# A change to a kernel

A Trainium2 kernel in Tile. Each change is traced through the code before it is run; then its result is given, and at the end why.

## The inputs

From the reference program:

~~~python
D_MODEL = 1024
BATCH = 1
SEQ = 512
DEPTH = 1
N_META = 16
HEAD_DIM = 64
SWA_Q_HEADS = D_MODEL // (2 * HEAD_DIM)
SWA_KV_HEADS = max(SWA_Q_HEADS // 4, 1)
SWA_GROUP = SWA_Q_HEADS // SWA_KV_HEADS
FOX_HEADS = D_MODEL // (2 * HEAD_DIM)
SWA_Q_W = SWA_Q_HEADS * HEAD_DIM
SWA_KV_W = SWA_KV_HEADS * HEAD_DIM
FOX_W = FOX_HEADS * HEAD_DIM
D_MIX = SWA_Q_W + FOX_W
OFF_QA = SWA_Q_W
OFF_KA = OFF_QA + SWA_KV_W
OFF_VA = OFF_KA + SWA_KV_W
OFF_QB = OFF_VA + FOX_W
OFF_KB = OFF_QB + FOX_W
OFF_VB = OFF_KB + FOX_W
D_PROJ = OFF_VB + FOX_HEADS
WINDOW = 128
BLOCK = 128
N_BUCKETS = 32
MAX_DISTANCE = 128
D_FF = -(-8 * D_MODEL // (3 * 256)) * 256
EPS = 1e-6
NEG_INF = -1e30
DEPTH_2 = 2
CONF_WIDTH = 512
CONF_KERNEL = 31
SC_WIDTH = 512
SC_KERNEL = 3
MLA_HEADS = 8
QK_NOPE = 64
QK_ROPE = 32
V_HEAD = 64
Q_LORA = 384
KV_LORA = 256
MLA_WIDTH = MLA_HEADS * V_HEAD
ROPE_THETA = 10000.0
Q_BLOCK = 128
N_BRANCH = 3
LN_EPS = 1e-5
RMS_EPS = 1e-6
ADA_SCALE = 0.5
def setup_inputs(seed=0):
    out = dict(first_inputs(seed))
    for name, value in second_inputs(seed + 1).items():
        if name != "x":
            out[name + "_2"] = value
    return out
def setup_inputs(seed=0):
    import zlib
    import numpy as np
    out = dict(_drawn_inputs(seed))
    spreads = {}
    factors = {'sinks': 8.0,
     'b_ada_2': 4.742,
     'conv_a_w_2': 3.335,
     'conv_a_b_2': 8.0,
     'ln_a_g_2': 8.0,
     'ln_a_b_2': 8.0,
     'w_a_out_2': 3.112,
     'q_norm_g_2': 8.0,
     'kv_norm_g_2': 8.0,
     'w_uq_2': 8.0,
     'w_ukv_2': 5.327,
     'w_c_out_2': 5.282}
    for name, (base, spread) in spreads.items():
        noise = np.random.default_rng([zlib.crc32(name.encode()), seed]).standard_normal(out[name].shape)
        drawn = base * np.exp(spread * noise) if base else spread * noise
        out[name] = __import__('jax').numpy.asarray(drawn.astype(out[name].dtype))
    for name, factor in factors.items():
        out[name] = (out[name] * factor).astype(out[name].dtype)
    return out
~~~

## The kernel

This version passes the check below. Parts that the changes do not touch are left out, as marked.

~~~python
from contextlib import ExitStack, nullcontext
import numpy as np
import concourse.bass as bass
import concourse.tile as tile
from concourse import mybir
from concourse._compat import with_exitstack
F32 = mybir.dt.float32
F32R = mybir.dt.float32r
BF16 = mybir.dt.bfloat16
I32 = mybir.dt.int32
AF = mybir.ActivationFunctionType
ALU = mybir.AluOpType
# ... lines 13 to 15 left out
P = 128
D = 1024
S = 512
NM = 16
L = S + NM
NB = S // P
# ... lines 22 to 31 left out
RATE_M = 3
class Cols:
    def __init__(self, parts):
        self.parts = [z.rearrange("p (k c) -> p k c", k=4) for z in parts]
    def __getitem__(self, key):
        return self.parts[key[1] // 4][:, key[1] % 4]
class Kern:
    def __init__(self, ctx, tc, t, out):
        self.tc, self.nc, self.t, self.out = tc, tc.nc, t, out
        ep = lambda **k: ctx.enter_context(tc.tile_pool(**k))
        self.const = ep(name="const", bufs=1)
        self.wp = ep(name="wp", bufs=3)
# ... lines 44 to 50 stand in the diff
        self.mmp = ep(name="mmp", bufs=4, space=PSUM)
        self.spp = ep(name="spp", bufs=3, space=PSUM)
        self.pvp = ep(name="pvp", bufs=1, space=PSUM)
        self.dram = ep(name="dram", bufs=1, space=DRAM)
        self.n = 0
        self.bg = []
        self.rate = 0
        self.ahead = AHEAD
        self.lat_w = []
    def early(self, offset):
        return nullcontext() if offset is None else self.tc.high_priority(offset=offset)
    def nm(self, s):
        self.n += 1
        return f"{s}_{self.n}"
    def slab(self, dt=F32, name="a"):
        return self.ap.tile([P, SL], dt, tag="a", name=self.nm(name))
    def tmp(self, dt=F32, name="f"):
        return self.fp.tile([P, SL], dt, tag="f", name=self.nm(name))
    def lrow(self, dt=F32, name="L"):
# ... lines 70 to 75 stand in the diff
        return self.qp.tile([P, 512], BF16, tag="junk", name=self.nm("junk"))[:, :n]
    def row(self, name="row"):
        return self.rowp.tile([P, D], F32, tag="row", name=self.nm(name))
    def small(self, n=8, dt=F32, name="sm"):
        return self.smp.tile([P, 8], dt, tag="sm", name=self.nm(name))[:, :n]
    def mm(self, name="mm"):
        return self.mmp.tile([P, 512], F32, tag="mm", name=self.nm(name))
    def sps(self, name="s"):
        return self.spp.tile([P, 512], F32, tag="s", name=self.nm(name))
    def pvs(self, name="pv"):
        return self.pvp.tile([P, 512], F32, tag="pv", name=self.nm(name))
    def cst(self, shape, dt=F32, name="c"):
# ... lines 88 to 91 left out
        mm(ps, lhsT=wh, rhs=xh, start=start, stop=False)
        mm(ps, lhsT=wh, rhs=xl, start=False, stop=False)
        mm(ps, lhsT=wl, rhs=xh, start=False, stop=stop)
    def wload(self, parts, n):
        nc = self.nc
        with self.tc.high_priority(offset=self.ahead):
# ... lines 98 to 102 left out
            nc.scalar.copy(hi[:, :n], raw[:, :n])
            nc.vector.tensor_tensor(lo[:, :n], raw[:, :n], hi[:, :n].bitcast(F32), op=ALU.subtract)
        return hi, lo
    def wrows(self, src):
        nc = self.nc
        with self.tc.high_priority(offset=self.ahead):
# ... lines 109 to 112 left out
            for c in range(2):
                sl = slice(c * 512, (c + 1) * 512)
                h, l = self.slab(F32R, "wrh")[:, :512], self.slab(F32R, "wrl")[:, :512]
                nc.scalar.copy(h, raw[:, sl])
                nc.vector.tensor_tensor(l, raw[:, sl], h.bitcast(F32), op=ALU.subtract)
# ... lines 118 to 129 left out
    def split(self, hi, lo, src, scale=None):
        nc = self.nc
        if scale is None:
            nc.scalar.copy(hi, src)
            nc.vector.tensor_tensor(lo, src, hi.bitcast(F32), op=ALU.subtract)
        else:
            nc.scalar.activation(hi, src, AF.Copy, scale=scale)
            nc.vector.scalar_tensor_tensor(lo, src, scale, hi.bitcast(F32), op0=ALU.mult, op1=ALU.subtract)
# ... lines 138 to 147 left out
            nc.vector.tensor_tensor(u, y, y, op=ALU.mult)
            nc.vector.tensor_tensor(u, u, b, op=ALU.mult)
        stt(y2, u, 1.5, y, op0=ALU.add, op1=ALU.mult)
        return y2
    def rms_cols(self, ss, n, width, eps):
        v = self.small(n, F32, "rv")[:ss.shape[0]]
        self.nc.vector.tensor_scalar(v, ss, 1.0 / width, eps, op0=ALU.mult, op1=ALU.add)
        return self.rsqrt(v, n)
    def bcast_row(self, dst, src, parts=P, eng=None):
        n = src.shape[-1]
        (eng or self.nc.sync).dma_start(dst, bass.AP(src.tensor, src.offset, [[0, parts], [1, n]]))
    def step(self, k=1):
# ... lines 160 to 173 stand in the diff
                credit -= 1.0
        for f in fillers:
            f()
    def setup(self):
        nc, t = self.nc, self.t
        self.xr = []
        def xload(b):
            r = self.row("x") if b < 3 else self.lrow(F32, "x")[:, :D]
            nc.sync.dma_start(r, t["x"][0, b * P:(b + 1) * P, :])
            self.xr.append(r)
        self.ones_r = self.cst([P, P], F32R, "ones")
        self.ones = self.ones_r.bitcast(F32)
        nc.gpsimd.memset(self.ones, 1.0)
        self.hot = self.ones_r.unsqueeze(1).to_broadcast([P, 4, P])
# ... lines 188 to 191 left out
        self.ident = self.cst([P, P], F32, "ident")
# ... lines 193 to 197 left out
        nc.sync.dma_start(raw[:NM, :D], t["meta_tokens"])
        for i, nme in enumerate(("ln_pre_mix", "ln_pre_ffn", "c_2")):
            nc.sync.dma_start(raw[32 + i:33 + i, :D], t[nme])
        nc.sync.dma_start(self.ident, t["cmat"][:, :P])
        self.meta = raw[:NM, :D]
# ... lines 203 to 210 left out
        ps = self.pvs("vps")
        for k in range(KD):
            nc.tensor.transpose(ps[:, 4 * k:4 * k + 3], raw[32:35, k * P:(k + 1) * P], self.ident[32:35, 32:35])
# ... lines 214 to 216 left out
    def squares(self, src, a, b, dve=False):
# ... lines 218 to 232 left out
    def start(self):
# ... lines 234 to 240 left out
        self.squares(mr, v[:NM, 0:1], v[:NM, 3:4], dve=True)
# ... lines 242 to 248 left out
        nc.scalar.activation(mr, mr, AF.Copy, scale=r[:NM, 0:1])
# ... lines 250 to 254 left out
        with self.tc.high_priority(offset=50):
            self.to_feat(xr[:2], hi, lo, NM, self.g_mix, self.mm)
# ... lines 257 to 260 left out
        self.to_feat(xr[2:], hi, lo, NM + 256, self.g_mix, self.sps)
        self.xr = self.meta = None
    def warm(self, n):
        ps = self.pvs("warm")
        for i in range(n):
            self.nc.tensor.matmul(ps, lhsT=self.ones_r, rhs=self.hot, start=True, stop=True)
    def meta_feat(self, m):
        nc = self.nc
        ps = self.pvs("mT")
        for k in range(KD):
            nc.tensor.transpose(ps[:, k * NM:(k + 1) * NM], m[:, k * P:(k + 1) * P], self.ident[:NM, :NM])
        km = lambda z: z[:, :KD * NM].rearrange("p (k m) -> p k m", m=NM)
        mt, mhi, mlo = km(self.quarter("pm")), km(self.slab(F32R, "mhi")), km(self.slab(F32R, "mlo"))
        nc.vector.tensor_tensor(mt, km(ps), self.g_mix.unsqueeze(2).to_broadcast([P, KD, NM]), op=ALU.mult)
        self.split(mhi, mlo, mt)
        for k in range(KD):
            for z, src in zip(self.hn[k], (mhi, mlo)):
                nc.gpsimd.tensor_copy(z[:, :NM], src[:, k].bitcast(F32))
        self.mhl = mhi, mlo
    def meta_rep(self):
# ... lines 281 to 283 left out
        for half in range(2):
            pr = []
            for src in (mhi, mlo):
                z = self.slab(F32R, "hnm")
                nc.gpsimd.tensor_copy(z[:, :512].rearrange("p (k r m) -> p k r m", k=4, r=8),
                                      src[:, half * 4:half * 4 + 4].bitcast(F32).unsqueeze(2).to_broadcast([P, 4, 8, NM]))
                pr.append(z)
            self.hnm.append(pr)
    def swa_bias(self):
# ... lines 293 to 296 left out
        for h in range(2):
            ps = self.sps("E")
            nc.tensor.matmul(ps[:8, :264], lhsT=rb[:33, :8], rhs=oh[:33, h * 264:(h + 1) * 264], start=True, stop=True)
            nc.scalar.copy(E[:8, h * 264:(h + 1) * 264], ps[:8, :264])
# ... lines 301 to 308 left out
        Hm = self.quarter("pm")
        nc.sync.dma_start(Hm.rearrange("p (h m) -> p h m", h=8), quad(385, 8, NM))
        self.bias = []
        for g in range(4):
# ... lines 313 to 317 left out
            nc.vector.tensor_scalar(B[:, :, :NM], r31[:, 2 * g:2 * g + 2].unsqueeze(2).to_broadcast([P, 2, NM]), -1.0, None, op0=ALU.mult)
            nc.scalar.copy(B[:, :, NM:272], w)
            nc.scalar.copy(B[:, :, 272:288], Hm[:, 2 * g * NM:2 * (g + 1) * NM].rearrange("p (h m) -> p h m", h=2)[:, :, ::-1])
            nc.scalar.copy(B[:, :, 288:416], w[:, :, P:])
# ... lines 322 to 341 left out
    def proj_swa(self):
# ... lines 343 to 346 left out
        for h in range(2):
            if h == 1:
                self.k_half(1)
            for w, ps in zip(wq, qps):
                for k in range(KD):
                    self.mm3(ps[:, h * 256:(h + 1) * 256], (w[0][:, k], w[1][:, k]), self.hnr(k, NM + h * 256, NM + (h + 1) * 256), k == 0, k == KD - 1)
        kps = self.kps
        kf = self.slab(F32, "kaf")
        for ps, (a, b) in zip(kps, self.HALVES):
            nc.scalar.copy(kf[:, a:b], ps[:, :b - a])
        self.ka = []
        for b in range(NB):
# ... lines 359 to 361 left out
            w0 = NM if b == 0 else NM + (b - 1) * P
            for (d0, s0, m) in ((0, 0, NM), (NM, w0, n - NM)):
                nc.vector.tensor_copy(hi[:, d0:d0 + m], kf[:, s0:s0 + m])
                nc.vector.tensor_tensor(lo[:, d0:d0 + m], kf[:, s0:s0 + m], hi[:, d0:d0 + m].bitcast(F32), op=ALU.subtract)
# ... lines 366 to 368 left out
            self.qa.append(self.proj_q(*self.q_load(i)))
    def proj_q(self, hi, lo):
        ps = self.mm("q")
        for k in range(KD):
            self.mm3(ps, (hi[:, k], lo[:, k]), self.hnr(k, NM, L), k == 0, k == KD - 1)
        return self.q_out(ps)
    def q_out(self, ps):
        qh, ql = self.slab(F32R, "qh"), self.slab(F32R, "ql")
        self.split(qh[:, :512], ql[:, :512], ps, scale=-0.125)
        return qh, ql
    def proj_v(self):
        nc, t = self.nc, self.t
# ... lines 381 to 387 stand in the diff
        nc.vector.tensor_copy(self.identb, self.ident)
        nc.vector.tensor_copy(self.maskb, self.mk)
        mbA, mbF = self.slab(F32, "mbd"), self.slab(F32, "mbd")
        nc.sync.dma_start(mbA[:, :512], t["mbd"][:, :512])
        nc.sync.dma_start(mbF[:, :512], t["mbd"][:, 512:])
        fl = self.cst([P, 5, 8], F32, "fl")
        ws = {}
        def load(half):
            ws[half] = []
            for k0, kn in ((0, 3), (3, 3), (6, 2)):
                v = lambda r, kn=kn: r[:, :kn * 324].rearrange("p (k c) -> p k c", k=kn)
                src = lambda c0, n: w_in[k0 * P:(k0 + kn) * P, c0:c0 + n].rearrange("(k p) c -> p k c", p=P)
                if half == 0:
                    parts = [((lambda r, v=v: v(r)[:, :, :P]), src(640, P)),
                             ((lambda r, v=v: v(r)[:, :, P:324]), src(1792, 196))]
                else:
                    parts = [((lambda r, v=v: v(r)), src(1988, 324))]
                hi, lo = self.wload(parts, kn * 324)
# ... lines 406 to 411 stand in the diff
            ps = self.mm("v")
            for k in range(KD):
                if tb < 4:
                    xh, xl = self.hnr(k, NM + tb * P, NM + (tb + 1) * P)
                else:
                    xh, xl = (z[:, (k % 4) * P:(k % 4 + 1) * P] for z in self.hnm[k // 4])
                wh, wl = ws[half][k]
                o = ps[:, :324]
                nc.tensor.matmul(o, lhsT=xh, rhs=wh, start=(k == 0), stop=False)
                nc.tensor.matmul(o, lhsT=xh, rhs=wl, start=False, stop=False)
                nc.tensor.matmul(o, lhsT=xl, rhs=wh, start=False, stop=(k == KD - 1))
            if half == 0:
                if tb < 4:
                    nc.scalar.copy(self.va[:, tb * P:(tb + 1) * P], ps[:, :P])
                    nc.scalar.copy(self.vb[tb][:, :196], ps[:, P:324])
                else:
# ... lines 428 to 440 stand in the diff
        return [lambda tb=tb: prod(1, tb) for tb in range(5)]
    def forget(self):
        nc, t = self.nc, self.t
        fl = self.fl
        fv = lambda z: z[:, :40].rearrange("p (b h) -> p b h", b=5)
        bf = self.small(8, F32, "bf")
        self.bcast_row(bf, t["b_forget"][0])
        f, a = fv(self.quarter("pm")), fv(self.quarter("pm"))
        nc.vector.tensor_tensor(f, fl, bf.unsqueeze(1).to_broadcast([P, 5, 8]), op=ALU.add)
        nc.vector.scalar_tensor_tensor(a, f, -1.0, f, op0=ALU.mult, op1=ALU.max)
        nc.scalar.activation(a, a, AF.Exp, scale=-1.0)
        nc.scalar.activation(a, a, AF.Ln, bias=1.0)
        ls = fv(self.quarter("pmT"))
        nc.vector.scalar_tensor_tensor(ls, f, 0.0, a, op0=ALU.min, op1=ALU.subtract)
        self.ls = ls
    def forget_sums(self):
        nc, ls = self.nc, self.ls
        cum = self.slab(F32, "cum")
        ps = self.mm("cumm")
        nc.tensor.matmul(ps[:8, :NM], lhsT=ls[:NM, 4], rhs=self.tri[:NM, :NM], start=True, stop=True)
        nc.vector.tensor_copy(cum[:8, :NM], ps[:8, :NM])
        ps = self.mm("cum")
        for b in range(NB):
            o = ps[:8, b * P:(b + 1) * P]
            nc.tensor.matmul(o, lhsT=ls[:NM, 4], rhs=self.ones[:NM], start=True, stop=False)
# ... lines 466 to 468 left out
        nc.vector.tensor_copy(cum[:8, NM:L], ps[:8])
# ... lines 470 to 472 left out
        nc.vector.tensor_tensor(x[32:40, :L], cum[:8, :L], x[:8, :L].bitcast(F32), op=ALU.subtract)
        self.cb = [None] * 8
    def forget_rows(self, i):
        nc = self.nc
        sel = self.tmp(F32R, "sel")
        s3 = sel[:, :256].rearrange("p (h c) -> p h c", h=2)
        nc.gpsimd.memset(sel[:40, :256].bitcast(F32), 0.0)
        for p0 in (0, 32):
            nc.vector.tensor_copy(s3[p0:p0 + 8], self.ident[p0:p0 + 8, p0 + 2 * i:p0 + 2 * i + 2].unsqueeze(2).to_broadcast([8, 2, P]))
        for h in range(2):
            c = self.cb[2 * i + h] = self.slab(F32, "cb")
            for z in range(2):
                ps = self.mm("cb")
                sl = slice(z * 264, (z + 1) * 264)
                nc.tensor.matmul(ps[:, :264], lhsT=sel[:40, h * P:(h + 1) * P], rhs=self.xcum[:40, sl], start=True, stop=True)
                nc.scalar.copy(c[:, sl], ps[:, :264])
    def fox_k(self, i):
        st = {}
        def half(a, b):
            if a == 0:
                st["w"] = self.wcols(self.t["w_in"][0], 1280 + i * P, P)
                self.kb.append((self.slab(F32R, "kh"), self.slab(F32R, "kl")))
            (wh, wl), (kh, kl) = st["w"], self.kb[i]
# ... lines 496 to 504 left out
    def swa(self, mix, fillers):
        nc = self.nc
        st = {}
        def first(b, ih):
            n = 144 if b == 0 else 272
            if ih == 0:
                st[b, "pm"] = self.quarter("pm")
            kh, kl = self.ka[b]
            pa = [slice(64 * half, 64 * half + 64) for half in range(2)]
            tk = slice(b * P, (b + 1) * P)
            Lt = self.lrow().rearrange("p (u k) -> p u k", u=4)
            mn = self.small(8, F32, "mn")
            for ii in range(2):
                i = 2 * ih + ii
                qh, ql = self.qa[i]
                ps = [self.sps("s") for _ in range(2)]
                for q, k in ((qh, kh), (qh, kl), (ql, kh)):
                    for half in range(2):
                        nc.tensor.matmul(ps[half][:, :n], lhsT=q[pa[half], tk], rhs=k[pa[half]],
                                         start=(q is qh and k is kh), stop=(q is ql))
                for half in range(2):
                    h, u = i + 4 * half, 2 * half + ii
                    bias = self.bias[h][:, 272:416] if b == 0 else self.bias[h][:, :272]
                    nc.vector.tensor_tensor_reduce(Lt[:, u, :n], ps[half][:, :n], bias, 1.0, self.nsink[:, h:h + 1], ALU.add, ALU.min, mn[:, u:u + 1])
                    self.probs(Lt[:, u, :n], mn[:, u:u + 1], mn[:, 4 + u:5 + u])
            es = self.small(4, F32, "es")
            nc.vector.tensor_tensor(es.rearrange("p (h i) -> p h i", h=2), mn[:, :4].rearrange("p (h i) -> p h i", h=2),
                                    self.nsink.rearrange("p (h i) -> p h i", h=2)[:, :, 2 * ih:2 * ih + 2], op=ALU.subtract)
            nc.scalar.activation(es, es, AF.Exp)
            nc.vector.tensor_tensor(es, es, mn[:, 4:8], op=ALU.add)
            rd = self.small(4, F32, "rd")
            nc.vector.reciprocal(rd, es)
            pm = st[b, "pm"].rearrange("p (i h m) -> p h i m", i=4, h=2)
            for half in range(2):
                nc.vector.tensor_tensor(pm[:, half, 2 * ih:2 * ih + 2], Lt[:, 2 * half:2 * half + 2, :NM],
                                        rd[:, 2 * half:2 * half + 2].unsqueeze(2).to_broadcast([P, 2, NM]), op=ALU.mult)
            for u in range(4):
                nc.vector.tensor_scalar(Lt[:, u, NM:n], Lt[:, u, NM:n], rd[:, u:u + 1], None, op0=ALU.mult)
            st[b, ih] = Lt
        def second(b, ih):
            if ih == 0:
                st[b, "pv"] = self.pvs()
            pv, pr = st[b, "pv"], st.pop((b, ih))
            npc = 1 if b == 0 else 2
            pT = []
            for j in range(npc):
                tp = self.sps("pT")
                for u in range(4):
                    nc.tensor.transpose(tp[:, u * P:(u + 1) * P], pr[:, u, NM + j * P:NM + (j + 1) * P], self.ident)
                pT.append(self.ptile())
                nc.scalar.copy(pT[j], tp)
            for j in range(npc):
                vt = b - npc + 1 + j
                for half in range(2):
                    nc.tensor.matmul(pv[64 * half:64 * half + 64, ih * 256:(ih + 1) * 256],
                                     lhsT=self.va[:, vt * P + 64 * half:vt * P + 64 * half + 64],
                                     rhs=pT[j][:, half * 256:(half + 1) * 256], start=(ih == 0 and j == 0), stop=False)
            if ih == 1:
                self.meta_pv(pv, st.pop((b, "pm")), self.vmA)
                mix[b] = self.mix_split(pv)
        g = [(b, ih) for b in range(NB) for ih in range(2)]
        self.pipeline([lambda a=a: first(*a) for a in g], [lambda a=a: second(*a) for a in g], fillers)
    def meta_pv(self, pv, pm, vm):
        nc = self.nc
        tp = self.sps("pTm")
        nc.tensor.transpose(tp[:, :P], pm, self.ident)
        pT = self.quarter("pmT")
        nc.scalar.copy(pT, tp[:, :P])
        for i in range(4):
            nc.tensor.matmul(pv[:, i * P:(i + 1) * P], lhsT=vm[:, i * P:(i + 1) * P], rhs=pT, start=False, stop=(i == 3))
    def mix_split(self, pv):
        hi, lo = self.slab(F32R, "mxh"), self.slab(F32R, "mxl")
        self.split(hi[:, :512], lo[:, :512], pv)
        return hi, lo
    def fox(self, mix, fillers):
        nc = self.nc
        st = {}
        def first(i, b):
            n = NM + (b + 1) * P
            if b == 0:
                st[i, "pm"] = self.quarter("pm")
            cuts = [(0, n)] if n <= 512 else [(0, 264), (264, n)]
            (qh, ql), (kh, kl) = self.qb[i], self.kb[i]
            tk = slice(b * P, (b + 1) * P)
            Lt = self.lrow().rearrange("p (i k) -> p i k", i=2)
            mn = self.small(8, F32, "mn")
            pa = [slice(64 * half, 64 * half + 64) for half in range(2)]
            for ci, (c0, c1) in enumerate(cuts):
                last = ci == len(cuts) - 1
                ps = [self.sps("s") for _ in range(2)]
                for q, k, end in ((qh, kh, False), (qh, kl, False), (ql, kh, not last)):
                    for half in range(2):
                        nc.tensor.matmul(ps[half][:, :c1 - c0], lhsT=q[pa[half], tk], rhs=k[pa[half], c0:c1], start=(q is qh and k is kh), stop=end)
                for half in range(2):
                    if last:
                        nc.tensor.matmul(ps[half][:, c1 - c0 - P:c1 - c0], lhsT=self.identb, rhs=self.maskb, start=False, stop=True)
                    nc.vector.tensor_tensor_reduce(Lt[:, half, c0:c1], ps[half][:, :c1 - c0], self.cb[2 * i + half][:, c0:c1], 1.0,
                                                   BIG if ci == 0 else mn[:, 4 + half:5 + half], ALU.add, ALU.min,
                                                   mn[:, half:half + 1] if last else mn[:, 4 + half:5 + half])
            for half in range(2):
                self.probs(Lt[:, half, :n], mn[:, half:half + 1], mn[:, 2 + half:3 + half])
            rd = self.small(2, F32, "rd")
            nc.vector.reciprocal(rd, mn[:, 2:4])
            nc.vector.tensor_tensor(st[i, "pm"][:, 32 * b:32 * b + 32].rearrange("p (h m) -> p h m", h=2), Lt[:, :, :NM],
                                    rd.unsqueeze(2).to_broadcast([P, 2, NM]), op=ALU.mult)
            for half in range(2):
# ... lines 611 to 648 stand in the diff
        nc = self.nc
        ps, ws = {}, []
        def prod(k, b, w, cs=(0, 1)):
            xh, xl = acts(k, b)
            for c in cs:
                o = ps[b][c]
                nc.tensor.matmul(o, lhsT=xh, rhs=w[0][c], start=(k == 0), stop=False)
                nc.tensor.matmul(o, lhsT=xh, rhs=w[1][c], start=False, stop=False)
                nc.tensor.matmul(o, lhsT=xl, rhs=w[0][c], start=False, stop=(k == kt - 1))
        def step(k):
            if k == 0:
                for n, b in enumerate(blocks):
# ... lines 661 to 671 left out
        def close(bs):
            with self.early(URGENT if tail else 0):
                post({b: ps.pop(b) for b in bs})
# ... lines 675 to 683 left out
    def add_rms(self, xs, g, ps):
# ... lines 685 to 687 left out
        for j, x in enumerate(xs):
            for c, p in enumerate(ps[j]):
                sl = slice(c * 512, (c + 1) * 512)
                y = self.tmp(name="yr")[:, :512]
                nc.vector.scalar_tensor_tensor(y, p, r[:, j:j + 1], g[c][:, :512], op0=ALU.mult, op1=ALU.mult)
                nc.vector.tensor_tensor(x[:, sl], x[:, sl], y, op=ALU.add)
    def to_feat(self, rows, hi, lo, c0, scale, bank, bias=None):
# ... lines 695 to 697 left out
        for kk in range(0, KD, g):
            ps = bank("fT")
            for u in range(g):
                for j in range(n):
                    nc.tensor.transpose(ps[:, (n * u + j) * P:(n * u + j + 1) * P], rows[j][:, (kk + u) * P:(kk + u + 1) * P], self.ident)
            todo = []
            for u in range(g):
# ... lines 705 to 708 left out
                if bias is None:
                    nc.scalar.activation(h, src, AF.Identity, scale=s, bias=0.0)
                    todo.append(lambda l=l, src=src, s=s, h=h: nc.vector.scalar_tensor_tensor(
                        l, src, s, h.bitcast(F32), op0=ALU.mult, op1=ALU.subtract))
                else:
                    v = self.tmp(name="uv")[:, :w]
                    nc.scalar.activation(v, src, AF.Identity, scale=s, bias=bias[:, k:k + 1])
                    nc.scalar.copy(h, v)
                    todo.append(lambda l=l, v=v, h=h: nc.vector.tensor_tensor(l, v, h.bitcast(F32), op=ALU.subtract))
            for f in todo:
                f()
    def first_block(self, finish):
# ... lines 721 to 759 left out
        def feat(blocks, bank):
            with self.early(EARLY["f"][max(blocks[0] - 1, 0)]):
                self.to_feat([rows.pop(b) for b in blocks], *self.hn2, blocks[0] * P, self.g_ffn, bank)
# ... lines 763 to 765 left out
        pb = self.tokmm(acts, wrow, KD, (2, 3), post, [self.sps] * 3 + [self.pvs], tail=3)
# ... lines 767 to 772 left out
        self.kb = self.qb = self.cb = self.vb = None
        self.ffn(h_d, finish, pb, feat, kept, keep)
    def ffn(self, h_d, finish, before, feat, ws, keep):
# ... lines 776 to 783 left out
        def fin(pg, pu):
# ... lines 785 to 789 left out
            s = self.tmp(name="silu")[:, :S]
# ... lines 791 to 804 left out
        for w, ps in zip(ws, pss):
# ... lines 806 to 838 left out
        pb = self.tokmm(acts, wrow, KF, (2, 3), post, [self.sps] * 3 + [self.pvs], tail=3)
# ... lines 840 to 854 left out
    def lp_rows(self, src):
        g = [self.ptile("bc") for _ in range(2)]
# ... lines 857 to 885 left out
    def layer_consts(self, l):
        nc, t = self.nc, self.t
        r = self.tmp(name="lrows")
        nc.gpsimd.memset(r[:39, :512], 0.0)
        for src, r0, n, w in ((t["conv_a_w_2"][l], 0, 31, 512), (t["conv_b_w_2"][l], 31, 3, 512),
                              (t["conv_a_b_2"][l:l + 1], 34, 1, 512), (t["ln_a_g_2"][l:l + 1], 35, 1, 512),
                              (t["ln_a_b_2"][l:l + 1], 36, 1, 512), (t["q_norm_g_2"][l:l + 1], 37, 1, 384),
                              (t["kv_norm_g_2"][l:l + 1], 38, 1, 256)):
            nc.sync.dma_start(r[r0:r0 + n, :w], src)
        ps = self.pvs("lc")
        for c in range(4):
            nc.tensor.transpose(ps[:, c * 40:c * 40 + 39], r[:39, c * P:(c + 1) * P], self.ident[:39, :39])
# ... lines 898 to 912 left out
    def ada(self, l):
# ... lines 914 to 917 left out
        st = {}
        def init(third):
            st[third] = acc = self.row("acc")
            nc.gpsimd.memset(acc, 0.0)
            nc.sync.dma_start(acc[0:1, :], t["b_ada_2"][l:l + 1, third * D:(third + 1) * D])
        def add(third, k):
            w = self.lrow(F32, "wada")[:, :D]
            nc.sync.dma_start(w, t["w_ada_2"][l, k * P:(k + 1) * P, third * D:(third + 1) * D])
            nc.vector.scalar_tensor_tensor(st[third], w, self.cact[:, k:k + 1], st[third], op0=ALU.mult, op1=ALU.add)
        def total(third):
            acc, g = st.pop(third), self.row("arow")
            for c in range(2):
                sl = slice(c * 512, (c + 1) * 512)
                hi, lo = self.tmp(F32R, "ach")[:, :512], self.tmp(F32R, "acl")[:, :512]
                self.split(hi, lo, acc[:, sl])
                ps = self.pvs("ada")
                for z in (hi, lo):
                    nc.tensor.matmul(ps[0:1], lhsT=self.ones_r[:, 0:1], rhs=z, start=(z is hi), stop=(z is lo))
                nc.scalar.copy(g[0:1, sl], ps[0:1])
            nc.sync.dma_start(gd[third], g[0:1, :])
        def turn(third):
            g = self.quarter("pm")
            nc.sync.dma_start(g[:KD], gd[third].rearrange("a (k p) -> (a k) p", p=P))
            ps = self.pvs("adac")
            nc.tensor.transpose(ps[:, :KD], g[:KD], self.ident[:KD, :KD])
            nc.vector.tensor_scalar(cols[:, third], ps[:, :KD], float(third), None, op0=ALU.add)
        q = []
        for third in range(3):
            q.append(lambda third=third: init(third))
            for k in range(KD):
                q.append(lambda third=third, k=k: add(third, k))
                if third:
                    if k == 2:
                        q.append(lambda third=third: total(third - 1))
                    if k == 6:
                        q.append(lambda third=third: turn(third - 1))
        q.append(lambda: total(2))
        self.bg += q
    def colsum(self, ps, c0, src):
        for b in range(NB):
            self.nc.tensor.matmul(ps[:, c0 + b:c0 + b + 1], lhsT=src[:, b * P:(b + 1) * P], rhs=self.ones[:, 0:1], start=True, stop=True)
    def allsum(self, src):
        hi, lo = self.tmp(F32R, "ash")[:, :S], self.tmp(F32R, "asl")[:, :S]
        self.split(hi, lo, src)
        ps = self.sps("as")
# ... lines 963 to 965 left out
    def spread(self, cols, d):
        self.nc.vector.tensor_tensor(d.rearrange("p (b c) -> p b c", b=NB), cols.unsqueeze(2).to_broadcast([P, NB, P]),
                                     self.ident.unsqueeze(1).to_broadcast([P, NB, P]), op=ALU.mult)
# ... lines 969 to 979 left out
    def tanh_half(self, src, name="th"):
        o = self.tmp(name=name)[:, :src.shape[-1]]
        self.nc.scalar.activation(o, src, AF.Tanh, scale=0.5)
# ... lines 983 to 999 left out
        for w, ps in zip(self.lat_w, self.lat):
            self.proj(w, 0, 256, P, ps)
    def layer(self, l, finish, xd):
# ... lines 1003 to 1007 left out
        for w, ps in zip(self.lat_w, self.lat):
# ... lines 1009 to 1011 left out
        lat.append(self.proj(self.lat_load(w_in, 5), m=96, ps=self.lat_bank("lat")))
        raw, sq = [], []
        for i in range(5):
            r = self.slab(F32, "latr")[:, :S]
            s = self.slab(F32, "lsq")[:, :S]
            nc.scalar.copy(r, lat[i])
# ... lines 1018 to 1022 left out
        def lat_stats():
            for a, b in ((0, 1), (0, 2), (3, 4)):
                tt(sq[a], sq[a], sq[b], op=ALU.add)
            ps = self.pvs("ls")
# ... lines 1027 to 1074 left out
        K = []
# ... lines 1076 to 1088 left out
        V = []
        for b in range(NB):
            ps = self.mm("V")
            bl = slice(b * P, (b + 1) * P)
# ... lines 1093 to 1097 left out
            v = self.slab(F32, "V")[:, :S]
            nc.scalar.copy(v, ps)
            V.append(v)
# ... lines 1101 to 1104 left out
        def uq(i):
# ... lines 1106 to 1126 left out
            else:
                rr = rope_next.pop()
# ... lines 1129 to 1137 left out
        def b1(i):
            px = self.proj(self.wcols(w_in, 1536 + i * P, P))
            bt["x"] = self.tmp(name="xb")[:, :S]
            nc.scalar.copy(bt["x"], px)
        def b2(i):
            pg = self.proj(self.wcols(w_in, 2560 + i * P, P))
            pb = self.tmp(name="pb")
# ... lines 1145 to 1163 left out
        for i in range(4):
            g = [lambda i=i, f=f: f(i) for f in (cgate, b1, b2, b3, b4)]
# ... lines 1166 to 1169 left out
        self.mla(Q, K, V, cg, oc, fill)
        V = ql = None
# ... lines 1172 to 1174 left out
        def ytile(w, jj, z):
            ps = self.mm("yt")
            cs = slice(jj * P, (jj + 1) * P)
# ... lines 1178 to 1208 left out
        M = self.allsum(s[0])
# ... lines 1210 to 1220 left out
        ps = self.pvs("lv")
# ... lines 1222 to 1226 left out
        for c in range(4):
            v = conv[c]
            tt(v, v, R, op=ALU.mult)
            th = self.tmp(name="lth")[:, :S]
# ... lines 1231 to 1248 left out
        def post(ps):
            n = len(ps)
            st = self.smp.tile([P, n, 2, 6], F32, tag=f"bn{n}", bufs=2, name=self.nm("bn"))
            mv = self.small(2 * n, F32, "mv").rearrange("p (b i) -> p b i", i=2)
            v = self.small(n, F32, "lv")
            for j, b in enumerate(ps):
                xr = rows[b] = self.lrow(F32, "xr")[:, :D] if b == 3 else self.row("xr")
                nc.sync.dma_start(xr, xd[b * P:(b + 1) * P, :])
                for c, p in enumerate(ps[b]):
                    sl = slice(c * 512, (c + 1) * 512)
                    z = self.tmp(name="z")[:, :512]
                    tt(z, p, gb[0][c], op=ALU.mult)
                    stt(xr[:, sl], xr[:, sl], float(np.float32(4.0 ** 0.25)), z, op0=ALU.mult, op1=ALU.add)
                    nc.vector.bn_stats(st[:, j, c], xr[:, sl])
                nc.vector.bn_aggr(mv[:, j], st[:, j].rearrange("p c s -> p (c s)"))
            ts(v, mv[:, :, 1], 1e-5, None, op0=ALU.add)
            r = self.rsqrt(v, n)
            for j, b in enumerate(ps):
                for c in range(2):
                    x = rows[b][:, c * 512:(c + 1) * 512]
                    stt(x, x, mv[:, j, 0:1], gb[1][c], op0=ALU.subtract, op1=ALU.mult)
# ... lines 1270 to 1278 left out
        p0 = self.tokmm(acts, wrow, KD, (0, 1), post, [self.sps] * 3 + [self.pvs])
        for j in range(KD):
# ... lines 1281 to 1283 left out
            y = self.tmp(name="ya")[:, :S]
# ... lines 1285 to 1290 left out
            if j:
                p0.pop(0)()
        p0.pop(0)()
        m = ga = af = None
        for src in (self.adav[l][2][0], t["ln_g_2"][l], t["ln_b_2"][l]):
# ... lines 1296 to 1325 left out
    def rope_parts(self, ps, n):
        nc = self.nc
        a, b = self.tmp(name="ra"), self.tmp(name="rb")
# ... lines 1329 to 1337 left out
    def mla(self, Q, K, V, cg, oc, fillers):
        nc = self.nc
        st = {}
        def first(i, b):
            n = (b + 1) * P
            tk = slice(b * P, n)
            Lt = self.lrow().rearrange("p (h k) -> p h k", h=2)
            mn = self.small(4, F32, "mn")
            for half in range(2):
                kr = 128 if half else 96
                (qh, ql), (kh, kl) = Q[i][half], K[i][half]
                ps = self.sps("s")
                nc.tensor.matmul(ps[:, :n], lhsT=qh[:kr, tk], rhs=kh[:kr, :n], start=True, stop=False)
                nc.tensor.matmul(ps[:, :n], lhsT=qh[:kr, tk], rhs=kl[:kr, :n], start=False, stop=False)
                nc.tensor.matmul(ps[:, :n], lhsT=ql[:kr, tk], rhs=kh[:kr, :n], start=False, stop=False)
                nc.tensor.matmul(ps[:, tk], lhsT=self.identb, rhs=self.maskb, start=False, stop=True)
                nc.vector.tensor_reduce(mn[:, half:half + 1], ps[:, :n], axis=AX.X, op=ALU.min)
                nc.scalar.activation(Lt[:, half, :n], ps[:, :n], AF.Exp, scale=-1.0, bias=mn[:, half:half + 1],
                                     accum_out=mn[:, 2 + half:3 + half])
            rd = self.small(2, F32, "rd")
            nc.vector.reciprocal(rd, mn[:, 2:4])
            for half in range(2):
                nc.vector.tensor_scalar(Lt[:, half, :n], Lt[:, half, :n], rd[:, half:half + 1], None, op0=ALU.mult)
# ... lines 1361 to 1383 stand in the diff
                self.split(hi[:, :S], lo[:, :S], om)
                oc.append((hi, lo))
# ... lines 1386 to 1392 stand in the diff
    nc = tc.nc
    K.adav, K.lcol = {}, {}
    xd = [K.dram.tile([S, D], F32, name=f"x_d{l}") for l in range(2)]
    us = {}
    def enter(l):
        def finish(blocks, rows, bank):
            if blocks is None:
                return K.layer_begin(l, us[l], bank)
            for b in blocks:
                nc.sync.dma_start(xd[l][b * P:(b + 1) * P, :], rows[b])
            if blocks[0] == 0:
                us[l] = [K.slab(F32R, "uh") for _ in range(KD)], [K.slab(F32R, "ul") for _ in range(KD)]
            with K.early(EARLY[l][max(blocks[0] - 1, 0)]):
                K.to_feat([rows.pop(b) for b in blocks], *us[l], blocks[0] * P, K.adav[l][1], bank, K.adav[l][0])
        return finish
    def leave(blocks, rows, bank):
        for b in blocks or ():
            r = rows.pop(b)
            for c in range(2):
                sl = slice(c * 512, (c + 1) * 512)
# ... lines 1413 to 1464 left out
~~~

## The check

Each version is built for the chip and then run in the instruction-level simulator with its race detector on. The run must end, and the outputs must be finite and agree with the reference within bounds. A version can fail by a data race, a semaphore race, a deadlock, NaN or inf, wrong values, a read of memory that it has not written, or a refusal by the build. The simulator fills memory that was never written with NaN and refuses most reads of bytes that still belong to an earlier tile. Tile gives a tile its slot at its first write; tiles of one tag take their slots in the order in which the code first writes them, while other ready work may be reordered; a deadlock over slots is found when the kernel is built.

## Change 1, to the kernel above

~~~diff
--- before.py
+++ after.py
@@ -44,7 +44,7 @@
         self.rowp = ep(name="rowp", bufs=3)
         self.ap = ep(name="ap", bufs=57)
         self.lp = ep(name="lp", bufs=3)
-        self.tp = ep(name="tp", bufs=2)
+        self.tp = ep(name="tp", bufs=9)
         self.fp = ep(name="fp", bufs=4)
         self.qp = ep(name="qp", bufs=2)
         self.smp = ep(name="smp", bufs=32)
@@ -70,6 +70,11 @@
         return self.lp.tile([P, 2 * SL], dt, tag="L", name=self.nm(name))
     def ptile(self, name="pT"):
         return self.tp.tile([P, 512], F32, tag="pT", name=self.nm(name))
+    def pt_part(self, st, i, b, half):
+        if b in (0, 1, 3):
+            st[i, "pt", half, b] = self.ptile()
+        z = st[i, "pt", half, b % 2 if b < 3 else b]
+        return z[:, 384:] if b == 0 else z[:, :(b + 1) * P]
     def quarter(self, name):
         return self.qp.tile([P, P], F32, tag=name, name=self.nm(name))
     def junk(self, n=512):
@@ -160,14 +165,16 @@
         for _ in range(k):
             if self.bg:
                 self.bg.pop(0)()
-    def pipeline(self, first, second, fillers, lead=1):
+    def pipeline(self, first, second, fillers, lead=1, third=()):
         n, credit, fillers = len(first), 0.0, list(fillers)
         rate = len(fillers) / (n + lead)
-        for i in range(n + lead):
+        for i in range(n + (2 * lead if third else lead)):
             if i < n:
                 first[i]()
-            if i >= lead:
+            if lead <= i < n + lead:
                 second[i - lead]()
+            if third and i >= 2 * lead:
+                third[i - 2 * lead]()
             credit += rate
             while credit >= 1.0 and fillers:
                 fillers.pop(0)()
@@ -381,7 +388,7 @@
         w_in = t["w_in"][0]
         self.vb = [self.slab(F32, "vb") for _ in range(NB)]
         self.va = self.slab(F32, "va")
-        self.vmF, self.vmA = self.slab(F32, "vmF"), self.slab(F32, "vmA")
+        self.vmF, self.vmA = self.slab(F32R, "vmF"), self.slab(F32, "vmA")
         self.meta_rep()
         self.identb = self.cst([P, P], BF16, "idb")
         self.maskb = self.cst([P, P], BF16, "mkb")
@@ -406,6 +413,11 @@
                 hv, lv = v(hi), v(lo)
                 for kk in range(kn):
                     ws[half].append((hv[:, kk], lv[:, kk]))
+        def vm_rows(c, src):
+            v, z = self.tmp(name="vm")[:96, c], self.vmF[:, c]
+            nc.vector.tensor_tensor(v, src[:96], mbF[:96, c], op=ALU.mult)
+            nc.scalar.copy(z[:96], v)
+            nc.vector.tensor_tensor(z[32:64], v[32:64], z[32:64].bitcast(F32), op=ALU.subtract)
         def prod(half, tb):
             if half not in ws:
                 load(half)
@@ -428,13 +440,13 @@
                     nc.vector.tensor_tensor(self.vmA[:, :512].rearrange("p (i c) -> p i c", i=4),
                                             ps[:, :P].unsqueeze(1).to_broadcast([P, 4, P]),
                                             mbA[:, :512].rearrange("p (i c) -> p i c", i=4), op=ALU.mult)
-                    nc.vector.tensor_tensor(self.vmF[:, :196], ps[:, P:324], mbF[:, :196], op=ALU.mult)
+                    vm_rows(slice(0, 196), ps[:, P:324])
             else:
                 nc.scalar.copy(fl[:, tb], ps[:, 316:324])
                 if tb < 4:
                     nc.scalar.copy(self.vb[tb][:, 196:512], ps[:, :316])
                 else:
-                    nc.vector.tensor_tensor(self.vmF[:, 196:512], ps[:, :316], mbF[:, 196:512], op=ALU.mult)
+                    vm_rows(slice(196, 512), ps[:, :316])
         self.fl = fl
         for tb in range(5):
             prod(0, tb)
@@ -611,38 +623,50 @@
                 nc.vector.tensor_scalar(Lt[:, half, NM:n], Lt[:, half, NM:n], rd[:, half:half + 1], None, op0=ALU.mult)
             st[i, b] = Lt
         def second(i, b):
-            if b == 0:
-                st[i, "pv"] = self.pvs()
-            pv, Lt = st[i, "pv"], st.pop((i, b))
+            Lt = st.pop((i, b))
             n = (b + 1) * P
-            tk = slice(b * P, n)
             if b == NB - 1:
                 tp, pm = self.sps("pTm"), st.pop((i, "pm"))
                 for c in range(NB):
-                    nc.tensor.transpose(tp[:32, c * P:(c + 1) * P], pm[:, 32 * c:32 * c + 32], self.ident)
-                pmT = self.tmp(name="pmT")[:32, :S]
-                nc.scalar.copy(pmT, tp[:32])
-            pT = []
+                    nc.tensor.transpose(tp[:96, c * P:(c + 1) * P], pm[:, 32 * c:32 * c + 32].unsqueeze(1).to_broadcast([P, 3, 32]), self.ident)
+                pmT = self.tmp(F32R, "pmT")[:96, :S]
+                nc.scalar.copy(pmT, tp[:96])
+                nc.vector.tensor_tensor(pmT[64:96], tp[64:96], pmT[64:96].bitcast(F32), op=ALU.subtract)
+            pT = st[i, "pT", b] = []
             for half in range(2):
                 tp = self.sps("pT")
                 for j in range(b + 1):
                     nc.tensor.transpose(tp[:, j * P:(j + 1) * P], Lt[:, half, NM + j * P:NM + (j + 1) * P], self.ident)
-                pT.append(self.ptile())
-                nc.scalar.copy(pT[half][:, :n], tp[:, :n])
-            for j in range(b + 1):
-                for half in range(2):
-                    h = 2 * i + half
-                    nc.tensor.matmul(pv[64 * half:64 * half + 64, tk], lhsT=self.vb[j][:, h * 64:(h + 1) * 64],
-                                     rhs=pT[half][:, j * P:(j + 1) * P], start=(b == 0), stop=False)
+                pT.append(self.pt_part(st, i, b, half))
+                nc.scalar.copy(pT[half], tp[:, :n])
             if b == NB - 1:
-                nc.tensor.matmul(pv, lhsT=self.vmF[:32, i * P:(i + 1) * P], rhs=pmT, start=False, stop=True)
+                st[i, "pmT"] = pmT
+        def third(i, b0, b1):
+            if b0 == 0:
+                st[i, "pv"] = self.pvs()
+            pv = st[i, "pv"]
+            for b in range(b0, b1 + 1):
+                pT = st.pop((i, "pT", b))
+                for j in range(b + 1):
+                    for half in range(2):
+                        h = 2 * i + half
+                        nc.tensor.matmul(pv[64 * half:64 * half + 64, b * P:(b + 1) * P], lhsT=self.vb[j][:, h * 64:(h + 1) * 64],
+                                         rhs=pT[half][:, j * P:(j + 1) * P], start=(b == 0), stop=False)
+            if b1 == NB - 1:
+                nc.tensor.matmul(pv, lhsT=self.vmF[:96, i * P:(i + 1) * P], rhs=st.pop((i, "pmT")), start=False, stop=True)
                 mix.append(self.mix_split(pv))
         u = [(i, b) for i in range(4) for b in range(NB)]
-        for s in range(len(u) + 1):
+        for s in range(len(u) + 2):
             if s < len(u):
                 first(*u[s])
-            if s:
+            if 0 < s <= len(u):
                 second(*u[s - 1])
+            if s > 1:
+                i, b = u[s - 2]
+                if b == NB - 1:
+                    third(i, 2 if i == 3 else 0, b)
+                elif i == 3 and b == 1:
+                    third(i, 0, b)
             for f in fillers.get(s, ()):
                 f()
     def tokmm(self, acts, wrow, kt, blocks, post, banks, tail=0):
@@ -1361,23 +1385,24 @@
             st[i, b] = Lt
         def second(i, b):
             n = (b + 1) * P
-            tk = slice(b * P, n)
-            if b == 0:
-                st[i] = self.pvs()
-            pv, Lt = st[i], st.pop((i, b))
-            pT = []
+            Lt = st.pop((i, b))
+            pT = st[i, "pT", b] = []
             for half in range(2):
                 tp = self.sps("pT")
                 for j in range(b + 1):
                     nc.tensor.transpose(tp[:, j * P:(j + 1) * P], Lt[:, half, j * P:(j + 1) * P], self.ident)
-                pT.append(self.ptile())
-                nc.scalar.copy(pT[half][:, :n], tp[:, :n])
-            for j in range(b + 1):
-                for half in range(2):
-                    h = 2 * i + half
-                    nc.tensor.matmul(pv[64 * half:64 * half + 64, tk], lhsT=V[j][:, h * 64:(h + 1) * 64],
-                                     rhs=pT[half][:, j * P:(j + 1) * P], start=(b == 0), stop=(b == NB - 1 and j == b))
-            if b == NB - 1:
+                pT.append(self.pt_part(st, i, b, half))
+                nc.scalar.copy(pT[half], tp[:, :n])
+        def third(i, b1):
+            st[i] = pv = self.pvs()
+            for b in range(NB):
+                pT = st.pop((i, "pT", b))
+                for j in range(b + 1):
+                    for half in range(2):
+                        h = 2 * i + half
+                        nc.tensor.matmul(pv[64 * half:64 * half + 64, b * P:(b + 1) * P], lhsT=V[j][:, h * 64:(h + 1) * 64],
+                                         rhs=pT[half][:, j * P:(j + 1) * P], start=(b == 0), stop=(b == NB - 1 and j == b))
+            if b1 == NB - 1:
                 om = self.lrow(F32, "om")[:, :S]
                 nc.vector.scalar_tensor_tensor(om, st.pop(i), 0.5, cg.pop(i), op0=ALU.mult, op1=ALU.mult)
                 hi, lo = self.slab(F32R, "och"), self.slab(F32R, "ocl")
@@ -1386,7 +1411,9 @@
                 Q.pop(i)
                 K[i] = None
         u = [(i, b) for i in range(4) for b in range(NB)]
-        self.pipeline([lambda a=a: first(*a) for a in u], [lambda a=a: second(*a) for a in u], fillers)
+        after = lambda a: third(*a) if a[1] == NB - 1 else None
+        self.pipeline([lambda a=a: first(*a) for a in u], [lambda a=a: second(*a) for a in u], fillers,
+                      third=[lambda a=a: after(a) for a in u])
 @with_exitstack
 def body(ctx, tc, t, out):
     K = Kern(ctx, tc, t, out)
~~~

### Trace

1. The diff, hunk by hunk.
   - `tp` goes from `bufs=2` to `bufs=9`; tag "pT" has 2048 B tiles, so the pool grows by 14336 B per partition.
   - `pt_part` is new: it creates or reuses a "pT" tile keyed `(i,"pt",half,b)`.
   - `pipeline` gains `third`, run two leads behind.
   - `vmF` becomes F32R. `vm_rows` fills 96 rows through a "f" tag tile.
   - `fox`: `pmT` becomes 96 rows of F32R, PV matmuls move to `third`, and the loop has one more trip.
   - `mla`: PV matmuls, `om`, the split and the `Q.pop` / `K[i] = None` lines move to `third`.

2. Space. Growth is 14 KiB. Among the visible pools are `ap` 57 slabs, `lp` 3, `fp` 4, `rowp` 3 x 4096 B and `tp` 9 x 2048 = 18432 B. `SL`, the `wp` tiles and most `const` tiles are left out, so no total can be formed. This stays an open risk.

3. `pt_part` columns. b=0 creates key 0 and returns `z[:, 384:]`, 128 columns. b=1 creates key 1 and returns `z[:, :256]`. b=2 takes key `2 % 2 = 0` and returns `z[:, :384]`. b=3 creates key 3 and returns `z[:, :512]`. Widths equal n = 128(b+1) in each case. Does b=2 overwrite b=0, still unread? Columns 0..383 and 384..511 are disjoint, so both survive. Each half has its own key.

4. "pT" slots in `fox`. One i uses 2 + 2 + 0 + 2 = 6 tiles. `third(0,0,3)` runs at s=5, after `second(1,0)` has added 2, so 8 are live against 9 slots. `second(1,1)` at s=6 adds the ninth and tenth, and the tenth needs a tile of i=0; all of those have their last reader in `third(0,...)`, already traced, and that reader needs nothing from s=6. No cycle. In `mla`, `third(i,3)` sits at trip 4i+5 behind `second(i+1,0)`: 8 again.

5. Loop ends in `fox`. len(u)=16, s runs 0..17. `second` is guarded by `0 < s <= 16`. s=15: `u[13]=(3,1)` calls `third(3,0,1)`; s=17: `u[15]=(3,3)` calls `third(3,2,3)`. For i=0, `u[3]` arrives at s=5 with b0=0. Keys `(i,"pT",b)` are each set once and popped once. At s=15 `second(3,2)` writes tile 0 before `third(3,0,1)` reads its columns 384.. : still disjoint.

6. PSUM bank "pv", one slot. The i=2 bank is consumed by `mix_split` at s=13, and `third(3,0,1)` asks for it at s=15. It stays open to s=17. Could a filler asking `pvs()` at s=15 or 16 stall? Its slot request follows i=3's, whose closing matmuls do not depend on a filler's bank. The old code held it from `second(i,0)` through `second(i,3)`, three trips of fillers for every i; the new window is two trips, for i=3 alone. The fillers' own text is left out.

7. Accumulation flags. `start=(b == 0)` is true only for j=0, once on partitions 0-63 and once on 64-127. The Trainium skill's PSUM page says the clear covers the bank on the quadrants written, so each half clears only its own two. Blocks 1..3 write columns whose bits are clear, overwrite at j=0, then add. The last `vmF` matmul adds on all 128 partitions over 512 columns already written. `third(3,2,3)` does not start again, as b is 2 and 3. Sound.

8. `pmT` and `vmF` terms. `pmT[0:64]` is hi, and `pmT[64:96]` is `tp - hi`. `vmF[0:32]` is hi, rows 32:64 become `v - hi`, rows 64:96 hi. The products are hi·hi, lo(v)·hi(p), hi(v)·lo(p), the three-term split used elsewhere. This needs rows 32:96 of `v` to repeat rows 0:32. Source rows repeat every 16 by `rearrange("p (k r m) ...", r=8)`. `mbF` rows 32:96 come from `t["mbd"]`, whose content is left out; rows 0:32 already serve every i, so the mask is not one 16-row block per head, and a period of 32 is consistent but not proved.

9. Legality and coverage of the partition slices. Starts 0, 32 and 64 with 96 or 32 rows; `v[32:64]` and `z[32:64]` share a quadrant. `tensor_tensor(pmT[64:96], tp[64:96], ...)` has one PSUM input. Both matmul operands are F32R and each is written by an instruction with F32R output. K=96 rows 0:96 are all written: `pmT` by the copy of `tp[:96]`, `vmF` by columns 0:196 and 196:512. Rows 96:128 of `vmF` are not read now.

10. The transpose input `pm[:, 32 * c:32 * c + 32].unsqueeze(1).to_broadcast([P, 3, 32])` has 128 partitions and 3 x 32 = 96 columns with a zero step, and output `tp[:96, ...]` is 96 x 128. A zero-step read is an ordinary element step in later dims; partitions still come from dim 0. `self.hot` already feeds a matmul with such a pattern as `rhs`. Whether the builder's transpose accepts three dims is not shown; the Trainium skill does not say.

11. "f" tag. `pmT` now lives from s=4i+4 across that trip's fillers to s=4i+5, leaving 3 of 4 slots. `forget_rows` takes one, `total` two at a time. The consumer, the `vmF` matmul, needs no "f" tile, so a waiting filler cannot hold it up. `vm_rows` takes one tile and drops it.

12. `pipeline`. With `third=()` the range is n+lead and `second` runs as before, so `swa` is unchanged. In `mla` the range is 18, `second` at 1..16, `third` at 2..17; `after` acts on b=3 only. `third` opens `pvs()`, walks b=0..3, with stop at b=3, j=3. `om` is a "L" tile: alive are Lt(i+1,1), Lt(i+1,0) and `om`, three of three, and Lt(i+1,0) is already transposed. `cg.pop(i)` and `Q.pop(i)` come a trip later; `first` no longer needs `Q[i]`. `V` is dropped only after `self.mla(...)` returns.

13. Weighing. No printed line yields a race, unwritten read or slot cycle. The riskiest new access is the shared tile of b=0 and b=2, closed by `z[:, 384:] if b == 0 else z[:, :(b + 1) * P]`. Remaining doubts, in the order met, are the build's view of the broadcast transpose and the space, then the period of `mbF`. The forecast is a pass.

Verdict before the run: it passes the check (chance of passing: 77 in 100).

### Result

The version was refused by the build.

~~~text
AssertionError: matmul: the stationary operand (lhsT) lowers to [[128, 128], [0, 3], [1, 32]], which must be a [K, M] pattern with exactly one free dimension (got 3 dims including the partition dim); slice or rearrange lhsT so its free dims merge (the compiler back end: "RHS AP can only have one free dimension")
  line 1441, in body: K.first_block(enter(0))
  line 791, in first_block: self.fox(mixF, {0: [r[1], k[2][0]], 1: [k[2][1]], 2: [q[2]], 4: [r[2], k[3][0]], 5: [k[3][1]], 6: [q[3]], 7: [r[3]],
  line 663, in fox: second(*u[s - 1])
  line 631, in second: nc.tensor.transpose(tp[:96, c * P:(c + 1) * P], pm[:, 32 * c:32 * c + 32].unsqueeze(1).to_broadcast([P, 3, 32]), self.ident)
~~~

## Trying a fix

The message says that the stationary operand lowers to `[[128, 128], [0, 3], [1, 32]]`: 128 partitions, then a repeat of 3 with step 0, then 32 columns. The last two cannot merge, so `lhsT` has two free dimensions where one is allowed. The trip is s=4, where `second(0, 3)` first reaches `b == NB - 1`. The change set it off with `pm[:, 32 * c:32 * c + 32].unsqueeze(1).to_broadcast([P, 3, 32])`; step 10 left this point open. `self.hot` is no precedent, since it is a moving operand. A repair has to put the same 32 transposed columns on partitions 0, 32 and 64 with a plain slice as input. Three transposes per block do so at the fault itself, without a wider `pm` tile or a further copy. No other printed stationary operand has a broadcast.

~~~diff
--- before.py
+++ after.py
@@ -629,5 +629,6 @@
                 tp, pm = self.sps("pTm"), st.pop((i, "pm"))
                 for c in range(NB):
-                    nc.tensor.transpose(tp[:96, c * P:(c + 1) * P], pm[:, 32 * c:32 * c + 32].unsqueeze(1).to_broadcast([P, 3, 32]), self.ident)
+                    for r in range(3):
+                        nc.tensor.transpose(tp[32 * r:32 * r + 32, c * P:(c + 1) * P], pm[:, 32 * c:32 * c + 32], self.ident)
                 pmT = self.tmp(F32R, "pmT")[:96, :S]
                 nc.scalar.copy(pmT, tp[:96])
~~~

Each input is now a 128 x 32 slice with one free dimension, and the outputs fill rows 0 to 95 of `tp`, so both readers find written data. No tile is added. The outputs start at partitions 0, 32 and 64, which are legal column tiles, and a clear reaches only its own quadrant. The hidden risks are the space of nine "pT" tiles and the left-out rows 32 to 95 of `mbd`. A pass is likelier than not. Chance of passing: 79 in 100.

The patched version was refused by the build.

~~~text
DOES NOT COMPILE: (Matmult: I-1977)Source Kernel "kernel:"File "kernel.py",line 632 [INTERNAL_ERROR] [NCC_IBIR151] PSUM partition on transpose matrix multiplication outputs must be 0, got partition 32 instead!
[cut]
~~~

### A second try, on top of the first

The first fault is gone: the message no longer concerns the free dimensions of `lhsT`. The patch fell short because it moved the repetition to the outputs. Line 632 now writes `tp[32 * r:32 * r + 32, ...]`; the compiler back end requires partition 0 for a transpose's output and got 32, which is r=1. The log is cut after the first frames. Both refusals leave one form: an output `tp[:96]` from partition 0, and an input of 96 columns in one free dimension. The three copies must therefore exist in SBUF before the transpose. A tile of 4 x 3 x 32 = 384 columns holds them for all blocks, filled by one broadcast copy of the kind that `meta_rep` already issues on `nc.gpsimd`. A "f" tile has the width and needs no larger pool.

~~~diff
--- before.py
+++ after.py
@@ -628,7 +628,9 @@
             if b == NB - 1:
                 tp, pm = self.sps("pTm"), st.pop((i, "pm"))
+                pm3 = self.tmp(name="pm3")[:, :384]
+                nc.gpsimd.tensor_copy(pm3.rearrange("p (c r m) -> p c r m", c=NB, r=3),
+                                      pm.rearrange("p (c m) -> p c m", c=NB).unsqueeze(2).to_broadcast([P, NB, 3, 32]))
                 for c in range(NB):
-                    for r in range(3):
-                        nc.tensor.transpose(tp[32 * r:32 * r + 32, c * P:(c + 1) * P], pm[:, 32 * c:32 * c + 32], self.ident)
+                    nc.tensor.transpose(tp[:96, c * P:(c + 1) * P], pm3[:, 96 * c:96 * c + 96], self.ident)
                 pmT = self.tmp(F32R, "pmT")[:96, :S]
                 nc.scalar.copy(pmT, tp[:96])
~~~

Columns 96c to 96c+95 are three copies of block c in one contiguous run, and each transpose writes from partition 0, so both refusals are met. `pm3` adds one short use of the "f" tag: its last readers come before `pmT` is written, so at most two of four slots are held there and nothing cycles. The pool does not grow. The left-out rows of `mbd` and the total space stay the main risks. Chance of passing: 83 in 100.

The patched version passed the check.

The run confirms that both refusals are gone; the patched version was not run on a chip. The patch cures the fault and gives up one "f" slot for a short time and adds a GpSimd copy before the transposes. Widening `pm` where `first` writes it is another place. "which are legal column tiles" is false of a transpose's output. "Both refusals leave one form" and "The three copies must therefore exist in SBUF before the transpose" go too far: neither message rules out a plain matmul, or the old transpose into `tp[:32]` with the other rows of `pmT` filled from there. No run tested a hunk alone.

## Why change 1 failed

A transpose computes `in.T @ identity`, as the Trainium skill's TensorE page gives it, so its input is the stationary operand. Two free dims with counts above 1 merge only if the outer step equals the inner step times the inner count; here that product is 1 x 32 = 32, and the broadcast's outer step is 0. That one free dim is required comes from the build's message. Before the change the input was a plain slice of `pm`, with one unit-step dim.

The first try's run showed a second rule: the compiler back end wants the output of a transpose to start at PSUM partition 0. A plain matmul is another matter: the `pv` matmuls write from partition 64. The old line wrote `tp[:32]`, which starts at 0, so it kept both rules.

On a chip. The build refuses this version, so no program exists and nothing reaches a chip.

The trace in hindsight. Step 10 went wrong. It had the right line and shape, but argued from "`self.hot` already feeds a matmul with such a pattern as `rhs`". That is the moving operand, so it proved nothing about `lhsT`. The other printed transposes in `fox`, `swa` and `mla` all pass an input that is a plain 2-D slice or a whole tile; none has a second free dim that cannot merge. That made this operand the only one of its kind among them, yet step 13 kept it as a mere doubt and named the shared b=0/b=2 tile as the riskiest access. The doubts over space and over the rows of `mbF` did not come true: the patched version keeps both lines as the change wrote them, and it passes. The slot, bank and trip counts of steps 4, 6, 11 and 12 hold on recount.

To carry over. When a change gives a transpose or a matmul's `lhsT` a broadcast view, write out its step and count pairs and check that the free dims merge into one; a multi-dim `rhs` that passes is no evidence for the stationary side. Check too that a transpose's output starts at PSUM partition 0; a plain matmul that writes from another partition is no evidence for it.
